# A change to a kernel

A Trainium2 kernel in Tile. Each change is traced through the code before it is run; then its result is given, and at the end why.

## The inputs

From the reference program:

~~~python
D_MODEL = 1024
BATCH = 1
SEQ = 512
DEPTH = 2
BLOCK = 128
EPS = 1e-6
HEAD_DIM = 64
SB_HEADS = 8
SW_HEADS = 8
SW_KV_HEADS = 2
SW_GROUP = SW_HEADS // SW_KV_HEADS
WINDOW = 128
SB_WIDTH = SB_HEADS * HEAD_DIM
SW_Q_WIDTH = SW_HEADS * HEAD_DIM
SW_KV_WIDTH = SW_KV_HEADS * HEAD_DIM
EVEN_SPLITS = [SB_WIDTH, SB_WIDTH, SB_WIDTH, SW_Q_WIDTH, SW_KV_WIDTH, SW_KV_WIDTH]
EVEN_IN_WIDTH = sum(EVEN_SPLITS)
EVEN_OUT_WIDTH = SB_WIDTH + SW_Q_WIDTH
REL_BUCKETS = 32
REL_MAX_DIST = 128
MLA_HEADS = 16
MLA_NOPE_DIM = 64
MLA_ROPE_DIM = 32
MLA_V_DIM = 64
MLA_Q_RANK = 384
MLA_KV_RANK = 256
MLA_DOWN_WIDTH = MLA_Q_RANK + MLA_KV_RANK + MLA_ROPE_DIM
ROPE_THETA = 10000.0
FFN_HIDDEN = -(-8 * D_MODEL // (3 * 256)) * 256
N_EVEN = (DEPTH + 1) // 2
N_ODD = DEPTH // 2
F32 = jnp.float32
DEPTH_2 = 1
MIX_DIM = D_MODEL
RWKV_HEADS = 8
RWKV_HEAD_DIM = 64
RWKV_DIM = RWKV_HEADS * RWKV_HEAD_DIM
LORA_W = 64
LORA_A = 64
LORA_G = 128
DIFF_HEADS = 4
DIFF_HEAD_DIM = 64
Q_BLOCK = 128
def setup_inputs(seed=0):
    out = dict(first_inputs(seed))
    for name, value in second_inputs(seed + 1).items():
        if name != "x":
            out[name + "_2"] = value
    return out
def setup_inputs(seed=0):
    import zlib
    import numpy as np
    out = dict(_drawn_inputs(seed))
    spreads = {}
    factors = {'even_sinks': 2.958,
     'mla_q_norm': 8.0,
     'mla_kv_norm': 7.014,
     'k_k_2': 8.0,
     'ln_x_b_2': 5.959,
     'lambda_q1_2': 4.301,
     'lambda_k1_2': 4.157,
     'lambda_q2_2': 5.789,
     'conv_b_2': 3.486}
    for name, (base, spread) in spreads.items():
        noise = np.random.default_rng([zlib.crc32(name.encode()), seed]).standard_normal(out[name].shape)
        drawn = base * np.exp(spread * noise) if base else spread * noise
        out[name] = __import__('jax').numpy.asarray(drawn.astype(out[name].dtype))
    for name, factor in factors.items():
        out[name] = (out[name] * factor).astype(out[name].dtype)
    return out
~~~

## The kernel

This version passes the check below. Parts that the changes do not touch are left out, as marked.

~~~python
import math
from contextlib import ExitStack
import numpy as np
import concourse.bass as bass
import concourse.tile as tile
from concourse import mybir
F32 = mybir.dt.float32
F32R = mybir.dt.float32r
I32 = mybir.dt.int32
AF = mybir.ActivationFunctionType
ALU = mybir.AluOpType
AX = mybir.AxisListType
# ... lines 13 to 15 left out
D = 1024
NT = 8
FF = 2816
NF = 22
# ... lines 20 to 30 left out
class Edge:
    def __init__(self, net):
        self.net, self.qs = net, [[], []]
        self.sums = net.pb[3].tile([128, S], F32, tag="p", name="sums")
# ... lines 35 to 45 left out
    def norm(self, i):
        net, nc, tt = self.net, self.net.nc, slice(2 * i, 2 * i + 2)
        n = len(self.qs[i])
        for j, q in enumerate(self.qs[i]):
            for t in (2 * i, 2 * i + 1):
                nc.tensor.matmul(self.sums[:, t:t + 1], q[:, t * 128:t * 128 + 128], net.ones[:, 0:1],
                                 start=j == 0 and t == 2 * i, stop=j == n - 1, skip_group_check=True)
        v = net.sm.tile([128, 2], F32, tag="v4", name="v4", bufs=4)
        nc.vector.tensor_scalar(out=v, in0=self.sums[:, tt], scalar1=1.0 / D, scalar2=1e-6, op0=ALU.mult, op1=ALU.add)
        col = net.rsqrt(v, [128, 2], "r4", EDGE)
        nc.vector.tensor_tensor(out=self.dg[:, tt, :], in0=net.ident.unsqueeze(1).to_broadcast([128, 2, 128]),
                                in1=col.unsqueeze(2).to_broadcast([128, 2, 128]), op=ALU.mult)
    def spread(self, i):
        nc = self.net.nc
        ps = self.sums[:, 256:512]
        nc.tensor.matmul(ps, self.net.ones, self.dg[:, 2 * i:2 * i + 2, :].rearrange("p a b -> p (a b)"), start=True, stop=True)
        nc.scalar.copy(out=self.r[:, HALVES[i]], in_=ps)
class Net:
    def __init__(self, tc, A, stack, dbg=None):
# ... lines 65 to 69 left out
        self.xp = stack.enter_context(tc.tile_pool(name="xp", bufs=1))
        self.sm = stack.enter_context(tc.tile_pool(name="sm", bufs=2))
        self.wk = stack.enter_context(tc.tile_pool(name="wk", bufs=2))
# ... lines 73 to 82 left out
    def gap(self, stack, name, at, to, side="left"):
        n = (to - at) % 128 // 4
        if n:
            p_ = stack.enter_context(self.tc.tile_pool(name=name, bufs=1, side=side))
# ... lines 87 to 98 left out
    def trig(self):
        nc = self.nc
        pos = self.xp.tile([128, S], I32, tag="xh0", name="posi")
# ... lines 102 to 108 left out
        v.tensor_scalar(out=a, in0=a, scalar1=self.col("freq"), scalar2=None, op0=ALU.mult)
# ... lines 110 to 120 left out
        v.tensor_scalar(out=n, in0=n, scalar1=self.col("rot_b"), scalar2=self.col("rot_c"), op0=ALU.mult, op1=ALU.add)
        yield
        v.scalar_tensor_tensor(out=a, in0=a, scalar=self.col("rot_a"), in1=n, op0=ALU.mult, op1=ALU.add)
# ... lines 124 to 127 left out
    def col(self, name, k=0, n=1):
        o = CV[name] + k
        return self.cv[:, o:o + n]
# ... lines 131 to 133 left out
    def pool(self, stack, name, bufs=1, space=None):
        kw = {"reuse_waits": "tile"} if space is None else {"space": space}
        return stack.enter_context(self.tc.tile_pool(name=name, bufs=bufs, **kw))
    def chunk(self, ap, eng=None, raw=None, parts=None):
# ... lines 138 to 141 left out
        hi, lo = parts or [self.wp.tile([128, 1024], F32R, tag=n_, name=n_, bufs=2) for n_ in ("whi", "wlo")]
# ... lines 143 to 202 left out
    def bcast(self, psp, col, name, tag="r"):
        nc = self.nc
        dg = self.sm.tile([128, 4, 128], F32, tag="dg", name="dg", bufs=1)
        nc.vector.tensor_tensor(out=dg, in0=self.ident.unsqueeze(1).to_broadcast([128, 4, 128]),
                                in1=col.unsqueeze(2).to_broadcast([128, 4, 128]), op=ALU.mult)
# ... lines 208 to 215 left out
    def rms(self, psp, dim, eps, name, tag="r"):
# ... lines 217 to 222 left out
        col = self.rsqrt(v, [128, 4], "r4", FAST[0])
        return col, self.bcast(psp, col, name, tag)
    def xsplit(self, gname, tag="x"):
        xh = [self.xp.tile([128, S], F32R, tag=f"{tag}h{k}", name=f"xh{k}") for k in range(NT)]
        xl = [self.xp.tile([128, S], F32R, tag=f"{tag}l{k}", name=f"xl{k}") for k in range(NT)]
        for k in range(NT):
            self.prep(k, self.x[k], self.col(gname, k), xh[k], xl[k])
        return xh, xl
    def even_attn(self):
        nc, A = self.nc, self.A
        with ExitStack() as st:
# ... lines 234 to 246 left out
            col, rbc = self.rms(pa, D, 1e-6, "rbc", "a")
            va = pp.tile([128, 4, 512], F32, name="va")
            vb = pp.tile([128, 4, 128], F32, name="vb")
            pss = [p_.tile([128, S], F32, tag=n_, name="psv") for p_, n_ in ((pz, "s"), (pz, "s"), (pz, "s"), (pg, "g"))]
            self.dense_tok(pss, [A["w_va"][c] for c in range(4)], 512, xh, xl, self.early)
            for t in range(4):
                nc.scalar.activation(out=va[:, t, :], in_=pss[t], func=AF.Copy, scale=col[:, t:t + 1])
# ... lines 254 to 266 left out
            def keys(wap, pool, tag):
# ... lines 268 to 276 left out
            def qk(p):
                q = queries(A["w_qka"][2 * p], 0.125, "a")
                return list(zip(q, keys(A["w_qka"][2 * p + 1], w2, "a")))
# ... lines 280 to 297 left out
            nc.vector.tensor_scalar(out=self.nsink, in0=self.col("sink", 0, 8), scalar1=-1.0, scalar2=None, op0=ALU.mult)
            x = qk(0)
            sb_pair(0, x)
            kb = keys(A["w_kb"][0], pp, "b")
# ... lines 302 to 311 left out
            xs, ys, late = {}, {0: y}, [read]
            for o_ in ORD.split():
# ... lines 314 to 316 left out
                elif o_[0] == "q":
                    ys[p] = queries(A["w_qb"][p], -0.125, "b")
                elif o_[0] == "b":
                    sb_pair(p, xs[p], o_[2:])
                else:
                    if late:
                        late.pop()(self.mark)
# ... lines 324 to 329 left out
    def sb_head(self, qk, tri, v, po, pz, w2):
# ... lines 331 to 333 left out
        (qq, ql), (kk, kh) = qk
        later = []
        for kb in (3, 2, 1, 0):
# ... lines 337 to 340 left out
            mm(z, kh[:, c], ql[:, kb * 128:], start=False, stop=True, skip_group_check=True)
# ... lines 342 to 344 left out
            if kb == 2:
                self.mark = at.ins
# ... lines 347 to 362 left out
            for o, n2, parts2, ones2 in later:
                for part in parts2:
                    mm(z[:, n - n2:n], ones2, part, start=False, stop=True, skip_group_check=True)
            later.append((kb, n, parts, ws[1]))
# ... lines 367 to 372 left out
    def sw_bias(self, pp, w2, pa):
# ... lines 374 to 391 left out
        def read(mark):
            with self.tc.issue_after(mark):
                nc.scalar.dma_start(out=bias, in_=dv[:, :, 0:256])
        return bias, read
    def sw_head(self, h, q, k, vb, o, bias, pa, pb, w2):
# ... lines 397 to 413 left out
        nc.scalar.activation(out=st[:, 8:12], in_=st[:, 0:4], func=AF.Exp, bias=self.col("sink", h))
# ... lines 415 to 434 left out
    def project_out(self, banks, w, oh, ol, cut):
        v_, g_ = self.nc.vector, self.nc.gpsimd
# ... lines 437 to 443 left out
        with right, self.tc.tile_pool(name="po", bufs=1, side="right") as pw, self.tc.manual_schedule(engines={mybir.EngineType.PE}):
            n, ws, jobs = 1024 - 128 * cut, [], []
# ... lines 446 to 449 left out
            for i, c in enumerate(HALVES):
                for m in range(8):
                    p_, n_ = banks[(8 * i + m) % len(banks)]
                    ps = p_.tile([128, S], F32, tag=n_, name="pso")[:, 0:256]
                    if not i:
                        ws.append([pw.tile([128, n], F32R, name=f"w{j}{m}") for j in "hl"])
                        self.chunk(self.A[w][m][:, cut * 128:], g_ if m in PJL else None, None, ws[m])
                    jobs.append((m, ps))
# ... lines 458 to 460 left out
                    for m_, ps in jobs:
# ... lines 462 to 464 left out
                    jobs = []
# ... lines 466 to 470 left out
    def mla_attn(self):
        nc, A = self.nc, self.A
        with ExitStack() as st:
# ... lines 474 to 478 left out
            col, rbc = self.rms(pr, D, 1e-6, "rbc")
# ... lines 480 to 487 left out
            kh, kl = [[[pp.tile([128, S], F32R, name=f"k{n}{e}{i}") for i in range(2)] for e in range(2)] for n in "hl"]
            tab = [pp.tile([128, S], F32, name=f"tab{e}") for e in range(2)]
            def down(m):
                p_, n_ = next(places)
                ps = p_.tile([128, S], F32, tag=n_, name="psd")
# ... lines 493 to 495 left out
            def latent(ms, base, gname, dim, name):
                for i, m in enumerate(ms):
# ... lines 498 to 500 left out
                    self.prep(i, c, self.col(gname, i), ch[base + i], cl[base + i])
# ... lines 502 to 526 left out
            for i in range(2):
                nc.scalar.copy(out=ke[0][i][64:128], in_=psr[64:128])
                nc.scalar.copy(out=ke[1][i][0:64], in_=psr[0:64])
                for e in range(2):
                    r = slice(64 - 64 * e, 128 - 64 * e)
                    self.split(kh[e][i][r], kl[e][i][r], ke[e][i][r], nc.gpsimd)
            oh, ol = [[self.xp.tile([128, S], F32R, tag=f"x{n}{k}", name=f"o{n}{k}") for k in range(8)] for n in "hl"]
            kw = None
            for p in range(8):
# ... lines 536 to 541 left out
                kt = [(ke[e][p % 2], kh[e][p % 2], kl[e][p % 2]) for e in range(2)]
# ... lines 543 to 628 left out
    def ffn(self, i, edge):
        nc, A = self.nc, self.A
        v_, s_ = nc.vector, nc.scalar
        wg, wd = A[f"w_gu{i}"], A[f"w_dn{i}"]
        NP = NF // 2
        ET = mybir.EngineType
        with ExitStack() as st:
# ... lines 636 to 638 left out
            pw = st.enter_context(self.tc.tile_pool(name="ffr", bufs=1, side="right"))
            pg = self.banks(*FFB[i])
            place = lambda n: pp.tile([128, 4, 256], F32R if n != "y" else F32, tag="a", name=n, bufs=8)
            own = [(pp, f"t{j}") for j in range(12)] + [(self.xp, f"x{n}{k}") for k in range(8) for n in "hl"]
            own = iter(own + own[8:12])
            two = lambda t: t.rearrange("p (a b) -> p a b", a=2)
            def piece():
                p_, tag = next(own)
# ... lines 647 to 649 left out
            def scaled(q):
                c = HALVES[q // 2]
                for k in range(4):
                    kk = k + 4 * (q % 2)
                    v_.scalar_tensor_tensor(out=y[q][:, k, :], in0=self.x[kk][:, c], scalar=self.col(f"ffn_norm{i}", kk),
# ... lines 655 to 659 left out
            def term(n, x, z):
                t[n] = place("y")
                v_.tensor_sub(out=t[n], in0=x(), in1=z())
                T[n] = self.parts4(t[n], piece)
# ... lines 664 to 666 left out
            def load(b, p, tag=None):
                if p < NP:
# ... lines 669 to 683 left out
            def later(n, fn):
                due.setdefault(now[0] + n, []).append(fn)
            def bank(name):
                return pg.tile([128, S], F32, name=name)
            def pre_c(p):
                sm[p] = pw.tile([128, 1024], F32, tag="s", name="s", bufs=1)
                v_.tensor_add(out=sm[p], in0=raw[2, p], in1=raw[3, p])
# ... lines 691 to 716 left out
            def gated(out, gate, up):
                s_.activation(out=out, in_=gate, func=AF.Silu)
                later(1, lambda: v_.tensor_tensor(out=out, in0=out, in1=up, op=ALU.mult))
            def hidden(p):
                if p < NP - 1:
                    done[p] = place("ah"), place("al")
                else:
                    done[p] = [pw.tile([128, 4, 256], F32R, tag=f"r{b}", name="a", bufs=2) for b in (2, 3)]
                h, l = done[p]
                s_.copy(out=h[:, 0, :], in_=hq[p])
                s_.copy(out=h[:, 1:4, :], in_=hr[p])
                v_.tensor_sub(out=l[:, 0, :], in0=hq[p], in1=f(h[:, 0, :]))
                v_.tensor_sub(out=l[:, 1:4, :], in0=hr[p], in1=f(h[:, 1:4, :]))
            def first(p):
                hq[p] = w2.tile([128, 256], F32, tag="hq", name="hq", bufs=3)
                gated(hq[p], p1[p][:, 0:256], p1[p][:, 256:512])
            def others(p):
                hr[p] = w2.tile([128, 3, 256], F32, tag="hr", name="hr", bufs=1)
                gated(hr[p], cs[p][:, :, 0, :], cs[p][:, :, 1, :])
            def each(n):
                if n == 0:
                    hq[0] = w2.tile([128, 256], F32, tag="hq", name="hq", bufs=3)
                elif 0 not in hr:
                    hr[0] = w2.tile([128, 3, 256], F32, tag="hr", name="hr", bufs=1)
                gated(hr[0][:, n - 1, :] if n else hq[0], quads[n][:, 0:256], quads[n][:, 256:512])
            def run(job, p):
                if job == "q":
                    _, n, q, start = p
                    if start:
                        quads[n] = bank("c")
                    mm(quads[n], (job, p), q, start)
# ... lines 748 to 754 stand in the diff
                    s1[p] = w2.tile([128, S], F32, tag="s1", name="s1", bufs=3)
                    s_.copy(out=s1[p], in_=p1[p])
                elif job == "b":
                    mm(p1[p], (job, p), "B21", False)
                    later(1, lambda: first(p))
                elif job == "c":
                    pb[p] = bank("pb")
                    mm(pb[p], (job, p), "T1", True)
                    m5[p] = self.sm.tile([128, S], F32, tag="rq", name="m5", bufs=1)
                    s_.copy(out=m5[p], in_=pb[p])
                    later(1, lambda: v_.tensor_tensor(out=m5[p], in0=m5[p], in1=s1[p], op=ALU.add))
                elif job == "d":
                    pa[p] = bank("pa")
                    mm(pa[p], (job, p), "T2", True)
                    u[p] = w2.tile([128, S], F32, tag="u", name="u", bufs=1)
                    v_.tensor_tensor(out=u[p], in0=s1[p], in1=pa[p], op=ALU.add)
                elif job == "e":
                    mm(pb[p], (job, p), "B22", False)
                    cs[p] = w2.tile([128, 3, 2, 256], F32, tag="c", name="c", bufs=1)
                    v_.tensor_tensor(out=cs[p][:, 0], in0=two(u[p]), in1=two(pb[p]), op=ALU.add)
                elif job == "f":
                    mm(pa[p], (job, p), "T3", False)
                    v_.tensor_tensor(out=cs[p][:, 2], in0=two(m5[p]), in1=two(pa[p]), op=ALU.add)
                elif job == "g":
                    mm(pa[p], (job, p), "T4", False)
                    v_.tensor_tensor(out=cs[p][:, 1], in0=two(s1[p]), in1=two(pa[p]), op=ALU.add)
                    if p < NP - 1:
                        later(1, lambda: others(p))
                        later(3, lambda: hidden(p))
                    else:
                        others(p)
                        later(2, lambda: hidden(p))
                else:
                    r, m, x0, x1 = p
                    ps = bank("pd")
                    wh, wl = ws.pop((job, p))
                    flat = lambda t, e: t[:, 2 * e:2 * e + 2, :].rearrange("p a b -> p (a b)")
                    for x in range(x0, x1):
                        for e in range(2):
                            c = slice(256 * (x - x0) + 128 * e, 256 * (x - x0) + 128 * e + 128)
                            self.mm3(ps, wh[:, c], wl[:, c], flat(done[x][0], e), flat(done[x][1], e),
                                     x == x0 and e == 0, x == x1 - 1 and e == 1)
                    v_.tensor_tensor(out=self.x[m], in0=self.x[m], in1=ps, op=ALU.add)
            q = lambda b, n, t, start: ("q", (b, n, t, start))
            jobs = [q("A11", 0, "B11", True), q("A21", 2, "B11", True), ("a", 1), ("a", 2),
                    q("A12", 0, "B21", False), q("A22", 2, "B21", False), ("b", 1), ("b", 2),
                    q("A11", 1, "B12", True), q("A21", 3, "B12", True), q("A12", 1, "B22", False), q("A22", 3, "B22", False)]
            rounds = [(r, min(r + ROUND, NP)) for r in range(0, NP, ROUND)]
# ... lines 803 to 809 stand in the diff
                    if j == "D":
                        jobs.append(next(D))
                    elif j != "G":
                        jobs.append((j, p))
                    elif p > 1:
                        jobs.append(("g", p - 1))
            jobs.append(("g", NP - 1))
            jobs += list(D)
            down, dq, nd = {}, [(n, j) for n, j in enumerate(jobs) if j[0] == "D"], [0]
            split_at = {}
            def loads(n):
                while nd[0] < len(dq) and dq[nd[0]][0] <= n + 7 and (nd[0] < 3 or dq[nd[0] - 3][1] in split_at):
                    r, m, x0, x1 = dq[nd[0]][1][1]
# ... lines 823 to 833 stand in the diff
                    if j == "e":
# ... lines 835 to 842 stand in the diff
                raw[key or (b, p)] = r
                nc.sync.dma_start(out=r, in_=wg[p, b])
            fetch = {0: [lambda: block(1, 2, None, 3)], 1: [lambda: block(0, 0, None, 3, "A11")],
                     2: [lambda: load(0, 1), lambda: block(2, 0, None, 3, "A21"), lambda: load(2, 1), lambda: load(3, 1)],
                     5: [lambda: load(3, 2)], 9: [lambda: load(1, 1)], 10: [lambda: load(2, 2)]}
            with self.tc.manual_schedule(engines={ET.PE, ET.DVE, ET.Activation, ET.SP}):
                with self.tc.high_priority(HP):
                    block(0, 0, None, 3, "A11")
                    block(2, 0, None, 3, "A21")
                    block(0, 1, None, 3)
                    block(0, 2, 0, 1)
                    block(1, 0, 1, 1, "A12")
                    block(3, 0, 2, 2, "A22")
                    block(1, 1, 3, 2)
                    for n in range(2):
                        ahead(n)
                    quadrant("B11", 0)
                    quadrant("B21", 1)
                for n, (j, p) in enumerate(jobs):
                    now[0] = n
                    for fn in due.pop(n, []):
# ... lines 864 to 875 stand in the diff
                        for _ in range(2):
                            next(trig, None)
                        if p[1] == 6 and (not i or FAST[1]):
                            for _ in trig:
                                pass
                            self.tables()
                for n in sorted(due):
                    for fn in due[n]:
                        fn()
    def squares(self, k, src, c=slice(0, S), tag="acc"):
        nc = self.nc
        if k == 0:
            if c.start == 0:
                self.acc = self.sm.tile([128, S], F32, tag=tag, name="acc", bufs=1)
            nc.scalar.activation(out=self.acc[:, c], in_=src[:, c], func=AF.Square)
        else:
            t = self.wk.tile([128, S], F32, tag="sqt", name="sqt")[:, c]
            nc.scalar.activation(out=t, in_=src[:, c], func=AF.Square)
            return nc.gpsimd.tensor_add(out=self.acc[:, c], in0=self.acc[:, c], in1=t)
    def bridge(self, psp):
        nc = self.nc
        gg = self.sm.tile([128, 8], F32, name="gg", bufs=1)
        nc.vector.tensor_tensor(out=gg, in0=self.col("final_norm", 0, 8), in1=self.col("ln_pre", 0, 8), op=ALU.mult)
        xh = [self.xp.tile([128, S], F32R, tag=f"xh{k}", name=f"xh{k}") for k in range(NT)]
        xl = [self.xp.tile([128, S], F32R, tag=f"xl{k}", name=f"xl{k}") for k in range(NT)]
        acc2 = self.sm.tile([128, S], F32, tag="rq", name="acc2", bufs=1)
        for k in range(NT):
            self.prep(k, self.x[k], gg[:, k:k + 1], xh[k], xl[k])
            gf = self.col("final_norm", k)
# ... lines 905 to 923 left out
        def keep(ks):
            pin = self.tc.keep_in_program_order
            if ks[0] == 0:
                got["b"] = self.bcast(psp, got["rf"], "rkv")
                self.hsp = self.A["scratch"].tile([NT, 128, S], F32, tag="hsp", name="hsp", bufs=1)
            for k in ks:
                pin(nc.vector.scalar_tensor_tensor(out=self.x[k], in0=self.x[k], scalar=self.col("final_norm", k), in1=got["b"], op0=ALU.mult, op1=ALU.mult))
                if k:
                    pin(nc.scalar.dma_start(out=self.hsp[k - 1], in_=self.x[k - 1]))
            if k == 7:
                pin(nc.scalar.dma_start(out=self.hsp[7], in_=self.x[7]))
        return xh, xl, norms, keep
# ... lines 936 to 951 left out
    def block2_attn(self):
        nc, A = self.nc, self.A
        v_, g_, s_, t_ = nc.vector, nc.gpsimd, nc.scalar, nc.tensor
        with ExitStack() as st:
# ... lines 956 to 961 left out
            xh, xl, norms, keep = self.bridge(pr)
            c8 = pp.tile([128, 64], F32, name="c8")
            omm, oka, hw0, ha0 = c8[:, 0:14], c8[:, 14:18], c8[:, 18:22], c8[:, 22:26]
            v_.tensor_scalar(out=omm, in0=self.col("mu", 0, 14), scalar1=-1.0, scalar2=1.0, op0=ALU.mult, op1=ALU.add)
            v_.tensor_scalar(out=oka, in0=self.col("k_a", 0, 4), scalar1=-1.0, scalar2=1.0, op0=ALU.mult, op1=ALU.add)
            v_.tensor_scalar(out=hw0, in0=self.col("w_decay0", 0, 4), scalar1=0.5, scalar2=None, op0=ALU.mult)
            v_.tensor_scalar(out=ha0, in0=self.col("w_iclr0", 0, 4), scalar1=0.5, scalar2=None, op0=ALU.mult)
            sel2 = self.col("headsel", 0, 2)
            rks = c8[:, 32:40]
            for t in range(4):
                v_.tensor_scalar(out=rks[:, 2 * t:2 * t + 2], in0=sel2, scalar1=self.col("r_k", t), scalar2=None, op0=ALU.mult)
# ... lines 973 to 981 left out
            for i in range(2):
                g_.memset(pb[i][:, 0:1], 0.0)
                g_.memset(e2[i][:, :, 0:1], 1.0)
# ... lines 985 to 992 left out
            def bank(name="psr"):
                p_, n_ = banks[npb[0] % 4]
                npb[0] += 1
                return p_.tile([128, S], F32, tag=n_, name=name)
# ... lines 997 to 1000 left out
            def shift(m, out, ps):
# ... lines 1002 to 1004 left out
                v_.scalar_tensor_tensor(out=out, in0=b[:, 0:S], scalar=self.col("mu", m), in1=out, op0=ALU.mult, op1=ALU.add)
# ... lines 1006 to 1008 left out
            def decays(t):
                d = T[t]
                sw = d["sw"] = w2.tile([128, S], F32, tag="sw", name="sw")
                aa = d["aa"] = w2.tile([128, S], F32, tag="aa", name="aa")
                tc_ = slice(t * 128, t * 128 + 128)
                ps = pc.tile([128, S], F32, tag="c", name="psw")
                t_.matmul(ps, lora[0:64, tc_], wa[0:64], start=True, stop=True)
                self.sigmoid(sw, ps, hw0[:, t:t + 1])
                ps = pc.tile([128, S], F32, tag="c", name="psa")
                t_.matmul(ps, lora[64:128, tc_], wa[64:128], start=True, stop=True)
                self.sigmoid(aa, ps, ha0[:, t:t + 1])
                v_.tensor_tensor_scan(out=sw, data0=smask, data1=sw, initial=0.0, op0=ALU.mult, op1=ALU.add)
                E2 = d["E2"] = e2[t % 2]
                s_.activation(out=E2[:, :, 1:65], in_=sw.rearrange("p (c t) -> p c t", t=64), func=AF.Exp, scale=-DECAY)
                s_.activation(out=sw, in_=sw, func=AF.Exp, scale=DECAY)
                v_.tensor_copy(out=dcs[:, t, :], in_=E2[:, :, 64])
            def project(t, name, m, mid=None, bufs=2):
                T[t][name] = w2.tile([128, S], F32, tag=name, name=name, bufs=bufs)
                shifted(m + t, T[t][name], g_ if name in WP else None, mid)
            def norm1(t):
                d = T[t]
                kk = d["kk"] = w2.tile([128, S], F32, tag="kk", name="kk")
                s_.activation(out=kk, in_=d["k"], func=AF.Square, scale=self.col("k_k", t))
                pn = py.tile([128, S], F32, tag="y", name="pn")
                for b in range(4):
                    t_.matmul(pn[:, 2 * b:2 * b + 2], kk[:, b * 128:b * 128 + 128], sel2, start=True, stop=True)
                n2 = self.sm.tile([128, 8], F32, tag="n2", name="n2")
                v_.tensor_scalar(out=n2, in0=pn[:, 0:8], scalar1=1e-24, scalar2=None, op0=ALU.max)
                rn = self.rsqrt(n2, [128, 8], "rn")
                rnb = d["rnb"] = self.wk.tile([128, 4, 2, 64], F32, tag="sqt", name="rnb")
                s_.copy(out=rnb, in_=rn.rearrange("p (b e) -> p b e", e=2).unsqueeze(3).to_broadcast([128, 4, 2, 64]))
            def norm2(t):
                d = T[t]
                k, kk, aa, sw, r, E2 = (d[n_] for n_ in ("k", "kk", "aa", "sw", "r", "E2"))
                pn = py.tile([128, S], F32, tag="y", name="pnb")
                for b in range(4):
                    t_.matmul(pn[:, b * 128:b * 128 + 128], d["rnb"][:, b].rearrange("p e f -> p (e f)"), self.ident, start=True, stop=True)
                v_.scalar_tensor_tensor(out=kk, in0=k, scalar=self.col("k_k", t), in1=pn, op0=ALU.mult, op1=ALU.mult)
                art = ar[t].rearrange("p (c x) k -> p c (x k)", x=2)
# ... lines 1048 to 1060 stand in the diff
                bh = d["bh"] = w2.tile([128, 4, 2, 64], F32, tag="aa", name="bh")
                kh = d["kh"] = w2.tile([128, 4, 2, 64], F32, tag="kk", name="kh")
                dc = dcs[:, t, :].rearrange("p (c x) -> p c x", x=2).unsqueeze(3).to_broadcast([128, 4, 2, 64])
                B4 = B.rearrange("p c (x y) -> p c x y", y=64)
                for x in range(2):
                    g_.tensor_tensor(out=bh[:, :, 1 - x, :], in0=B4[:, :, x, :], in1=dc[:, :, x, :], op=ALU.mult)
                g_.tensor_tensor(out=kh, in0=K, in1=dc, op=ALU.mult)
                if t == 0:
                    self.dump("ar0", ar[0].rearrange("p c t -> p (c t)"))
                    self.dump("bk0", bk[0].rearrange("p c t -> p (c t)"))
            def turn(t, name):
                d, c = T[t], slice(t * 128, t * 128 + 128)
                src = d[name]
                if name != "v":
                    src = src.rearrange("p b x y -> p (b x y)")
                pt = pr.tile([128, 4, 128], F32, tag="r", name="pt")
                for b in range(4):
                    t_.transpose(pt[:, b, :], src[:, b * 128:b * 128 + 128], self.ident)
                if name == "v":
                    s_.copy(out=vt[:, :, c], in_=pt)
                    return
                for x in range(2):
                    h0 = slice(64 * (x ^ (name == "bh")), 64 * (x ^ (name == "bh")) + 64)
                    s_.copy(out=bkt[h0, x::2, c], in_=pt[h0])
            def bonus(t):
                pbon = pc.tile([128, 4, 2], F32, tag="c", name="pbon")
# ... lines 1087 to 1091 left out
            places = [[(self.xp, f"x{i}") for i in range(4)], [(self.xp, f"x{i}") for i in range(4, 8)],
                      [(w2, "k"), (w2, "r"), (w2, "sw"), (pp, "wa")], [(pp, "lora"), (w2, "k"), (w2, "r"), (w2, "sw")]]
            G = pp.tile([128, 64, 32], F32, tag="dv", name="G")[:, 0:32, :]
            def within(t, ii):
                for i in ii:
                    par, e = i // 2, i % 2
                    p_, n_ = ((pc, "c"), (pc, "c"), (py, "y"), (pc, "c"))[i]
                    ps = p_.tile([128, 4, 128], F32, tag=n_, name="pslm")
# ... lines 1100 to 1102 left out
                    p_, n_ = places[t][i]
                    l_ = lms[par, e, t] = p_.tile([128, 4, 128], F32, tag=n_, name="lms")
                    v_.tensor_tensor(out=l_, in0=ps, in1=lmask[:, par, :].unsqueeze(1).to_broadcast([128, 4, 128]), op=ALU.mult)
                    for b in range(2):
                        u = slice(64 - 64 * par + 32 * b, 96 - 64 * par + 32 * b)
                        src = l_[u, :, 64 - 64 * par + 32 * b:96 - 64 * par + 32 * b]
                        if b:
                            g_.tensor_scalar(out=G[u, 2 * t + e::8, :], in0=src, scalar1=1.0, scalar2=None, op0=ALU.mult)
                        else:
                            s_.copy(out=G[u, 2 * t + e::8, :], in_=src)
            dp = [(pp, f"d{i}") for i in range(4)] + [(w2, "aa"), (w2, "aa"), (w2, "kk"), (w2, "kk")]
            dq, dk = [None] * 4, [None] * 4
            def diff_qk(i, eng, mid=None):
                h, w = i // 2, (dq, dk)[i % 2]
                if i % 2 == 0:
                    for j, w_ in ((1, dk), (0, dq)):
                        p_, n_ = dp[i + j]
                        w_[h] = p_.tile([128, S], F32, tag=n_, name=f"dqk{i + j}")
                ps = bank("psd")
                self.dense(ps, [A["w_in2"][14 + i]], xh, xl, eng, mid)
                v_.scalar_tensor_tensor(out=w[h], in0=ps, scalar=1.0 if i % 2 else -0.125, in1=rbc, op0=ALU.mult, op1=ALU.mult)
            def diff_v(half):
                pss = [p_.tile([128, 2, 256], F32, tag=n_, name="psdv") for p_, n_ in ((pz, "s"), (ptp, "t"))]
                for c in range(2):
                    hi, lo = self.chunk(A["w_dv"][2 * half + c], g_)
                    for j in range(4):
                        k, cc = 4 * c + j, slice(j * 256, j * 256 + 256)
                        for t in range(4):
                            o, tb = pss[t // 2][:, t % 2, :], slice(t * 128, t * 128 + 128)
                            for i, (a, b) in enumerate(((xh, hi), (xh, lo), (xl, hi))):
                                t_.matmul(o, a[k][:, tb], b[:, cc], start=k == 0 and i == 0 and t % 2 == 0,
                                          stop=k == 7 and i == 2, skip_group_check=True)
                        if k < 7:
                            yield
                for t in range(4):
                    s_.activation(out=dv[:, t, half * 256:half * 256 + 256], in_=pss[t // 2][:, t % 2, :], func=AF.Copy, scale=rc[:, t:t + 1])
            def slot(t, i):
                for n_ in SLOTS[0 if t == 0 else 2 if t == 4 else 1][i].split():
                    n_, x = (n_ + ":").split(":")[:2]
                    if n_ in ("turn", "bonus", "within", "late"):
# ... lines 1143 to 1150 stand in the diff
                    else:
                        {"norm1": norm1, "norm2": norm2, "decays": decays}[n_](t)
            with self.tc.manual_schedule(engines={mybir.EngineType.PE}):
                first = [bank(), bank()]
                ws = [self.chunk(A["w_in2"][m]) for m in range(2)]
                for ks in (range(7), (7,)):
                    for ps, (hi, lo) in zip(first, ws):
                        for k in ks:
                            c = slice(k * 128, k * 128 + 128)
                            self.mm3(ps, hi[:, c], lo[:, c], xh[k], xl[k], k == 0, k == 7)
                rc = norms()
                kr = [bank(), bank()]
                self.dense(kr[0], [A["w_in2"][6]], xh, xl)
                rbc = self.bcast(pr, rc, "rbc")
                shift(0, wa, first[0])
                s_.activation(out=wa[0:64], in_=wa[0:64], func=AF.Tanh)
                shift(1, gl, first[1])
                self.sigmoid(gl, gl, 0.0)
                for t in range(5):
                    for i, (name, m) in enumerate((("k", 6), ("r", 2), ("v", 10))):
                        steps = (lambda: slot(t, 2 * i)), (lambda: slot(t, 2 * i + 1))
                        if t == 0 and i < 2:
                            T[t][name] = w2.tile([128, S], F32, tag=name, name=name)
                            if i:
                                self.dense(kr[i], [A["w_in2"][m]], xh, xl, None, steps[0])
                            shift(m, T[t][name], kr[i])
                        elif t < 4:
# ... lines 1178 to 1186 left out
                for i in range(4, 8):
                    diff_qk(i, g_)
# ... lines 1189 to 1192 left out
            xs2, uv2, bv2, y2 = [pp.tile([128, 1056], F32, tag=f"bk{i}", name=n_)[:, 0:1024].rearrange("p (a b) -> p a b", a=2) for i, n_ in enumerate(("xs", "uv", "bv", "yy"))]
            yv = lambda t, c: t[:, c % 2, :].rearrange("p (h v) -> p h v", v=64)
            zero = pp.tile([128, S], F32R, tag="zq", name="zero")
            g_.tensor_scalar(out=zero.rearrange("p (a b) -> p a b", a=4), in0=self.ident.unsqueeze(1).to_broadcast([128, 4, 128]),
# ... lines 1197 to 1200 left out
            def rest():
# ... lines 1202 to 1205 left out
                for i in range(2):
                    S2.append(self.xp.tile([128, 4, 2, 64], F32, tag=f"xh{i}", name=f"S{i}"))
                    g_.memset(S2[i], 0.0)
# ... lines 1209 to 1211 left out
            def head_done(h):
                p_, n_ = dp[2 * h + 1]
                mh[4 + h] = p_.tile([128, S], F32R, tag=n_, name=f"mh{4 + h}")
                p_, n_ = dp[2 * h - 2] if h else (w2, "v")
                ml[4 + h] = p_.tile([128, S], F32R, tag=n_, name=f"ml{4 + h}", bufs=None if h else 1)
                self.split(mh[4 + h], ml[4 + h], dq[h])
            work = self.diff_heads(dq, dk, dv, dist2, lam, take, ptp, head_done)
            fill = lambda n, of=work: [next(of, None) for _ in range(n)]
            banks = {}
            def chunk_in(c):
                cp, par = c // 2, c % 2
                U, V = E[1 - par], E[par]
                p_, n_ = ((pr, "r"), (py, "y"))[c % 2]
                b = banks[c] = p_.tile([128, 512], F32, tag=n_, name="pxy")
# ... lines 1226 to 1229 left out
            def chunk_out(c):
# ... lines 1231 to 1235 left out
                if par:
                    bv, y = yv(bv2, cp), yv(y2, cp)
                    g_.tensor_tensor(out=bv, in0=vt[:, cp, :].rearrange("p (h v) -> p h v", v=64),
                                     in1=bon[:, cp, :].unsqueeze(2).to_broadcast([128, 8, 64]), op=ALU.mult)
                    g_.tensor_tensor(out=y, in0=y, in1=bv, op=ALU.add)
                    self.group_norm(y)
            def norm_out(cp):
# ... lines 1243 to 1245 left out
                for t in range(4):
                    s_.activation(out=yr[t][:, cp * 128:cp * 128 + 128], in_=pt[:, t, :], func=AF.Identity,
                                  scale=self.col("ln_x_w", t), bias=self.col("ln_x_b", t))
# ... lines 1249 to 1255 left out
            with self.tc.manual_schedule(engines={mybir.EngineType.PE}):
                TT = [pp.tile([128, 4, 2, 64], F32, tag=n_, name="TT") for n_ in ("pb0", "pb1", "e20", "e21")]
                pm = pp.tile([128, 4, 8, 32], F32, tag="bk2", name="pm")
                half = [(64 - 64 * par, slice(64 - 64 * par, 96 - 64 * par), slice(96 - 64 * par, 128 - 64 * par)) for par in range(2)]
                for t in range(4):
                    for _, lo, hi in half:
                        g_.memset(TT[t][hi, :, :, 0:32], 0.0)
# ... lines 1263 to 1284 left out
                for c in range(8):
# ... lines 1286 to 1307 left out
                    if c < 7:
# ... lines 1309 to 1311 left out
                        for e in range(2):
# ... lines 1313 to 1315 left out
                            else:
                                old = S2[c % 2][E[e], :, e, :]
                                g_.tensor_tensor(out=new, in0=old, in1=dcs[E[e], :, c:c + 1].to_broadcast([64, 4, 64]), op=ALU.mult)
# ... lines 1319 to 1333 left out
            for t in range(4):
# ... lines 1335 to 1337 left out
                self.split(mh[t], ml[t], yr[t], g_ if t in SPL else v_)
# ... lines 1339 to 1346 left out
            def weights(m):
# ... lines 1348 to 1350 left out
                elif m in (3, 7):
# ... lines 1352 to 1360 left out
            def early():
                dvt = pp.tile([128, 2, 1024], F32R, tag="dv", name="wk")
                own = [None, None, [pp.tile([128, 1056], F32R, tag=f"bk{i}", name="wk")[:, 0:1024] for i in (2, 3)], (dvt[:, 0, :], dvt[:, 1, :])]
                ws.extend(self.chunk(A["w_gu2"][m], None, None, own[m]) for m in range(NFIRST))
# ... lines 1365 to 1374 left out
            self.post(self.take, product, mh, ml, "ln_post", lambda m: mo[m // 2][:, m % 2, :], 2, weights,
                      lambda k, c: self.prep(k, self.x[k], self.col("ln_ffn_pre", k), xh[k], xl[k], c, "rkv"), early, after)
        return xh, xl, first
    def post(self, take, product, yh, yl, gname, spare, nh, kept, then, early=lambda: None, after=lambda i, mid: mid()):
# ... lines 1379 to 1381 left out
        for m in range(8 - nh):
# ... lines 1383 to 1386 left out
            nc.scalar.activation(out=mo[m], in_=ps, func=AF.Copy, scale=self.col(gname, m))
# ... lines 1388 to 1393 left out
        sums = take("n")
# ... lines 1395 to 1401 left out
        def half(i, at={}):
            c, qs, n = halves[i], [sq], 0
            for m, w in zip(range(8 - nh, 8), ws):
# ... lines 1405 to 1412 left out
                nc.scalar.activation(out=mo[m][:, c], in_=ps, func=AF.Copy, scale=self.col(gname, m))
                qs.append(q)
            return qs
        def norm(i, qs):
            tt = slice(2 * i, 2 * i + 2)
            for j, q in enumerate(qs):
                for t in (2 * i, 2 * i + 1):
                    nc.tensor.matmul(sums[:, t:t + 1], q[:, t * 128:t * 128 + 128], self.ones[:, 0:1],
                                     start=j == 0 and t == 2 * i, stop=j == nh, skip_group_check=True)
            v = self.sm.tile([128, 2], F32, tag="v4", name="v4", bufs=4)
            nc.vector.tensor_scalar(out=v, in0=sums[:, tt], scalar1=1.0 / D, scalar2=1e-6, op0=ALU.mult, op1=ALU.add)
            col = self.rsqrt(v, [128, 2], "r4", FAST[3])
            nc.vector.tensor_tensor(out=dg[:, tt, :], in0=self.ident.unsqueeze(1).to_broadcast([128, 2, 128]),
                                    in1=col.unsqueeze(2).to_broadcast([128, 2, 128]), op=ALU.mult)
# ... lines 1427 to 1453 left out
        v_ = self.nc.vector
# ... lines 1455 to 1496 left out
    def diff_heads(self, dq, dk, dv, dist2, lam, take, pt, done):
        nc = self.nc
        n4 = [(h, b) for h in range(4) for b in BORD[h]]
        sc, ws, po, sums, late = {}, {}, {}, {}, []
# ... lines 1501 to 1503 left out
        def squares(h):
            e = self.sm.tile([128, 4], F32, tag="deps", name="deps")
            nc.vector.scalar_tensor_tensor(out=e, in0=sums[h], scalar=1e-5 / (1.0 - LAM_INIT) ** 2, in1=sums[h], op0=ALU.mult, op1=ALU.mult)
            v4, _ = self.meansq(pt, 128 * (1.0 - LAM_INIT) ** 2, e, "t")
            r = self.rsqrt(v4, [128, 4], "r4", FAST[2])
            late.append((2, lambda: norm(h, r)))
        def norm(h, r):
            rb = self.bcast(pt, r, "rq", "t")
            nc.vector.scalar_tensor_tensor(out=dq[h], in0=dq[h], scalar=self.col("subln"), in1=rb, op0=ALU.mult, op1=ALU.mult)
            done(h)
        for i in range(16 + LAG[1]):
            if i < 16:
                h, b = n4[i]
                n = 128 * b + 128
                if i % 4 == 0:
                    sums[h] = self.sm.tile([128, 4], F32, tag="dsum", name="dsum")
                sb = sums[h][:, b:b + 1]
# ... lines 1521 to 1532 left out
            if j >= 0:
# ... lines 1534 to 1537 left out
                if j % 4 == 3:
# ... lines 1539 to 1541 left out
                    late.append((1, lambda h=h: squares(h)))
                yield
            due, late[:] = [g for n, g in late if n == 0], [(n - 1, g) for n, g in late if n]
            for g in due:
                g()
        while late:
            late.pop(0)[1]()
            yield
    def conv_ffn(self, xh, xl, first, out):
        nc, A = self.nc, self.A
        with ExitStack() as st:
            pp = self.pool(st, "cf", 1)
            w2 = self.pool(st, "cfw", 2)
            col, rbc = self.rms(self.last, D, 1e-6, "rq", "t")
# ... lines 1556 to 1622 left out
def tiles(w, cols=None):
    K, M = w.shape
    return np.ascontiguousarray(w.reshape(K // 128, 128, M // 128, 128).transpose(2, 1, 0, 3).reshape(M // 128, 128, K))
def ktiles(w, n):
    K, M = w.shape
    return np.ascontiguousarray(w.reshape(K // (128 * n), n, 128, M).transpose(0, 2, 1, 3).reshape(K // (128 * n), 128, n * M))
# ... lines 1629 to 1632 left out
def layout(I):
    I = {k: np.asarray(v) for k, v in I.items()}
# ... lines 1635 to 1675 left out
    sw = (r32 + 16) % 32
    o["w_mdn"] = tiles(wd[:, np.concatenate([384 + np.arange(256), 640 + np.concatenate([r32, sw, r32, sw]), np.arange(384)])])
    uq = I["mla_w_uq"][0]
    n64 = np.arange(64)
    rot = np.concatenate([64 + r32, 64 + sw])
# ... lines 1681 to 1708 left out
    vec("k_a", I["k_a_2"][0])
# ... lines 1710 to 1746 left out
    r0 = np.maximum(rel, 1).astype(np.float32)
# ... lines 1748 to 1758 left out
EDGE = 1
TPL = (4,)
AHEAD = 3
PJL = ()
PJN = (1, 3)
ATN = (0, 1)
ROUND = 3
EB = (2, 2, 1, 1, 7)
VF = (3, 2, 2, 2)
WARM = (13,)[0]
MG = (1, 0, 2, 3, 3)
PLACES = (0, 0, 1, 1, 0, 0)
FFB = ((0, 0, 1, 1, 1, 2, 2), (0, 0, 1, 1, 1, 2, 2))
NAT = (3, 9, 2)
NFIRST = (4,)[0]
OORD = (0, 1, 5, 6, 2, 3, 4)
KORD = (4, 5, 6, 0, 1, 2, 3, 7)
TAIL = (1,)
U = (0, 1, 2, 3)
V = (3, 2, 1, 0)
BORD = (U, U, U, U)
MKL = (1, 1)
MQL = (1, 1)
ORD = 'k1 b1 s0 k2 q1 k3 s1 q2 b2 b3 q3 s2 s3'
DONE = [4, 0, 1, 5, 2, 3, 6, 7]
ON_DVE = (11, 15)
SPL = (2, 3)
# ... lines 1786 to 1793 stand in the diff
FAST = (0, 0, 0, 1)
POOL = (1, 3, 5, 7)
def build(tc, A, out):
    with ExitStack() as st:
        A["scratch"] = st.enter_context(tc.tile_pool(name="scratch", bufs=2, space=DRAM))
        net = Net(tc, A, st)
        net.ffn(0, net.even_attn())
        net.ffn(1, net.mla_attn())
        net.conv_ffn(*net.block2_attn(), out)
def kernel(**inputs):
    import concourse.bacc as bacc
    from concourse.bass_utils import run_bass_kernel_spmd
    nc = bacc.Bacc("TRN2", target_bir_lowering=False, num_devices=1)
    arrays = layout(inputs)
    A = {n: nc.dram_tensor(n, a.shape, mybir.dt.from_np(a.dtype), kind="ExternalInput").ap() for n, a in arrays.items()}
    out = nc.dram_tensor("outT", (NT, 128, S), F32, kind="ExternalOutput").ap()
    with tile.TileContext(nc, schedule_with_timeline_sim=True) as tc:
        build(tc, A, out)
    r = run_bass_kernel_spmd(nc, [arrays], core_ids=[0])
    return np.ascontiguousarray(r.results[0]["outT"].reshape(D, S).T).reshape(1, S, D)
~~~

## The check

Each version is built for the chip and then run in the instruction-level simulator with its race detector on. The run must end, and the outputs must be finite and agree with the reference within bounds. A version can fail by a data race, a semaphore race, a deadlock, NaN or inf, wrong values, a read of memory that it has not written, or a refusal by the build. The simulator fills memory that was never written with NaN and refuses most reads of bytes that still belong to an earlier tile. Tile gives a tile its slot at its first write; tiles of one tag take their slots in the order in which the code first writes them, while other ready work may be reordered; a deadlock over slots is found when the kernel is built.

## Change 1, to the kernel above

~~~diff
--- before.py
+++ after.py
@@ -748,7 +748,7 @@
                     if not start:
                         later(1, lambda: each(n))
                         if n == 3:
-                            later(3, lambda: hidden(0))
+                            later(6, lambda: hidden(0))
                 elif job == "a":
                     p1[p] = bank("p1")
                     mm(p1[p], (job, p), "B11", True)
@@ -803,7 +803,7 @@
             D = iter([("D", (r, m, *r_)) for r, r_ in enumerate(rounds) for m in range(8)])
             for p in range(1, NP):
                 if p < 3:
-                    order = "cGdef"
+                    order = "cdGef"
                 else:
                     order = ("acGdbefDD", "aDcGDdDbeDf", "aDcDGdbef")[p % ROUND]
                 for j in order:
@@ -823,11 +823,11 @@
                     t = down[r, m, x0, x1] = early()
                     nc.sync.dma_start(out=t[:, :256 * (x1 - x0)], in_=wd[m][:, 256 * x0:256 * x1])
                     nd[0] += 1
-            def ahead(n):
+            def ahead(n, sums=True):
                 if n < len(jobs):
                     split(*jobs[n])
                     split_at[jobs[n]] = n
-                if n + 1 < len(jobs):
+                if n + 1 < len(jobs) and sums:
                     j, p = jobs[n + 1]
                     if j == "c":
                         pre_c(p)
@@ -835,8 +835,8 @@
                         pre_e(p)
             also = {0: [lambda: edge.norm(1)], 1: [lambda: edge.spread(1)]}
             turn = {2: lambda: quadrant("B12", 2), 3: lambda: quadrant("B22", 3),
-                    4: lambda: term("T1", lambda: y[2], lambda: y[0]), 6: lambda: term("T2", lambda: y[3], lambda: t["T1"]),
-                    8: lambda: term("T3", lambda: y[3], lambda: y[2]), 13: lambda: term("T4", lambda: y[1], lambda: t["T2"])}
+                    5: lambda: term("T1", lambda: y[2], lambda: y[0]), 7: lambda: term("T2", lambda: y[3], lambda: t["T1"]),
+                    9: lambda: term("T3", lambda: y[3], lambda: y[2]), 16: lambda: term("T4", lambda: y[1], lambda: t["T2"])}
             trig = self.trig() if i == 0 else iter(())
             def block(b, p, tag, n, key=None):
                 r = early() if tag is None else pw.tile([128, 1024], F32, tag=f"r{tag}", name="r", bufs=n)
@@ -864,12 +864,14 @@
                         fn()
                     for fn in fetch.get(n, []):
                         fn()
-                    ahead(n + 2)
+                    ahead(n + 2, n != 13)
                     if n > 4:
                         loads(n)
                     if n in turn:
                         turn[n]()
                     run(j, p)
+                    if n == 13:
+                        pre_c(2)
                     for fn in also.get(n, []):
                         fn()
                     if j == "D" and p[0] == len(rounds) - 1:
@@ -1048,13 +1050,13 @@
                 v_.scalar_tensor_tensor(out=art[:, :, 64:192].rearrange("p c (x k) -> p c x k", x=2), in0=kk.rearrange("p (c x t) -> p c x t", x=2, t=64),
                                         scalar=-1.0, in1=E2[:, :, 0:64].rearrange("p (c x) t -> p c x t", x=2), op0=ALU.mult, op1=ALU.mult)
                 v_.tensor_tensor(out=kk, in0=kk, in1=aa, op=ALU.mult)
-                g_.tensor_scalar(out=aa, in0=aa, scalar1=self.col("k_a", t), scalar2=oka[:, t:t + 1], op0=ALU.mult, op1=ALU.add)
+                v_.tensor_scalar(out=aa, in0=aa, scalar1=self.col("k_a", t), scalar2=oka[:, t:t + 1], op0=ALU.mult, op1=ALU.add)
                 v_.tensor_tensor(out=k, in0=k, in1=aa, op=ALU.mult)
                 bkv = bk[t]
                 B = bkv[:, :, 64:192]
                 K = bkv.rearrange("p c (x y) -> p c x y", y=64)[:, :, 0::3, :]
                 v_.tensor_tensor(out=B, in0=kk.rearrange("p (c t) -> p c t", t=128), in1=sw.rearrange("p (c t) -> p c t", t=128), op=ALU.mult)
-                v_.tensor_tensor(out=K, in0=k.rearrange("p (c x t) -> p c x t", x=2, t=64), in1=sw.rearrange("p (c x t) -> p c x t", x=2, t=64), op=ALU.mult)
+                self.keys = v_.tensor_tensor(out=K, in0=k.rearrange("p (c x t) -> p c x t", x=2, t=64), in1=sw.rearrange("p (c x t) -> p c x t", x=2, t=64), op=ALU.mult).ins
                 v_.tensor_tensor(out=art.rearrange("p c (x k) -> p c x k", k=64)[:, :, 0::3, :], in0=r.rearrange("p (c x t) -> p c x t", x=2, t=64),
                                  in1=E2[:, :, 1:65].rearrange("p (c x) t -> p c x t", x=2), op=ALU.mult)
                 g_.tensor_tensor(out=r, in0=r, in1=k, op=ALU.mult)
@@ -1143,8 +1145,14 @@
                         {"turn": lambda: turn(t - 1, x), "bonus": lambda: bonus(t - 1), "late": lambda: norm2(t - 1),
                          "within": lambda: within(t - 1, [int(x)])}[n_]()
                     elif n_ == "keep":
-                        if t < 2:
+                        if t == 0:
                             keep([int(c) for c in x])
+                        elif t == 1:
+                            with self.tc.issue_after(self.keys):
+                                keep([int(c) for c in x])
+                    elif n_ == "own":
+                        if t == 1:
+                            decays(t)
                     elif n_ == "next":
                         if t < 3:
                             decays(t + 1)
@@ -1786,8 +1794,8 @@
 FILLS = (2, 2, 1, 6, 6, 0, 0)
 LAG = (2, 3)
 WP = ()
-SLOTS = [["", "", "", "", "norm1 decays", "next keep:01"],
-         ["late keep:2", "turn:v keep:3", "keep:4", "within:0 within:1 norm1 keep:5", "turn:bh bonus keep:6", "next turn:kh within:2 within:3 keep:7"],
+SLOTS = [["", "", "", "", "norm1 decays", "keep:01"],
+         ["late keep:2", "turn:v own keep:3", "keep:4", "within:0 within:1 norm1 keep:5", "turn:bh bonus keep:6", "next turn:kh within:2 within:3 keep:7"],
          ["late", "turn:v", "", "within:0 within:1", "within:2 within:3 bonus", "turn:bh turn:kh"]]
 CUT = (5, 5)
 NEWT = 1
~~~

### Trace

1. The diff, in order.
 - `hidden(0)` delayed from `later(3` to `later(6`: tiles `ah`/`al`, tag "a", 8 bufs; reads `hq[0]`, `hr[0]`.
 - Job order for p = 1, 2 from "cGdef" to "cdGef": PSUM `pa`, `pb`; SBUF `u`, `cs`, `hr`.
 - `ahead` gains `sums`; it is false at n = 13, and `pre_c(2)` follows `run` there: tag "s", 1 buf.
 - `turn` terms move from 4, 6, 8, 13 to 5, 7, 9, 16: tag "a" and the `piece()` tags.
 - `norm2`: one op from gpsimd to vector; `self.keys` is recorded.
 - `slot`: `keep` at t == 1 sits under `issue_after(self.keys)`; new word `own`.
 - `SLOTS`: `next` leaves t = 0, and `own` enters t = 1.

2. Job numbers. The fixed list gives 0 to 11: q, q, a1, a2, q, q, b1, b2, and four q. At p = 1, G adds nothing because of `elif p > 1`. Before the change: c1 12, d1 13, e1 14, f1 15, c2 16, g1 17, d2 18, e2 19, f2 20. After it: c1 12, d1 13, e1 14, f1 15, c2 16, d2 17, g1 18, e2 19, f2 20. The new constant 13 is d1, and `ahead(15)` there would have called `pre_c(2)` for job 16, so the constants agree with this numbering.

3. `hidden(0)`. It is registered in job 11 (`n == 3`, not `start`), so it runs at 17. Does it still come after every term in tag "a"? First writes are y0 to y3, T1 at 5, T2 at 7, T3 at 9 and T4 at 16, which makes eight; then `ah` and `al` at 17. T4 is the last printed reader of `y[1]` (`lambda: y[1]`), and it precedes 17. The order of first writes matches the old one (T4 at 13, `hidden` at 14). `hr[0]` is read at 17, before any `hr[1]`. This closes.

4. Terms against their users. T1 at 5 feeds c1 at 12; T2 at 7 feeds d1 at 13; T3 at 9 feeds f1 at 15; T4 at 16 feeds g1 at 18. `own + own[8:12]` gives 12 + 16 + 4 = 32 pieces. At four pieces each, T4 takes the tags of pieces 8 to 11 again, which are B12's. B12 is read by jobs 8 and 9, before 16. The order of `next(own)` is unchanged.

5. `pre_c(2)` after job 13. Its split is `ahead(16)`, called at n = 14, so the sum precedes its reader. `pre_e(2)` comes from `ahead(18)` at n = 16, after d2's split at n = 15. The body of `split`, with any reload it emits, is left out and is not judged.

6. `pa` with d2 before g1. `pa[2] = bank("pa")` is first written at 17, while `pa[1]` is still accumulated at 18 by `mm(pa[p], (job, p), "T4", False)`. Can the two be live at once? That depends on how `self.banks(*FFB[i])` hands out its banks, which is left out. With a rotation over seven banks they differ; with a single bank for the name, the PE queue would stall. This stays undecided.

7. `u`, one buffer. `u[2]` is written at 17, and `u[1]` was last read by e1 at 14. It closes.

8. `cs`, one buffer: `cs[p] = w2.tile([128, 3, 2, 256], F32, tag="c", name="c", bufs=1)`, made in job e and written there by `v_.tensor_tensor(out=cs[p][:, 0]...)`. Who reads `cs[1]` last, and at which n? Job g1 writes `cs[1][:, 1]` and registers `later(1, lambda: others(p))`. `others(1)` calls `gated(hr[p], cs[p][:, :, 0, :], cs[p][:, :, 1, :])`. That issues Silu on the Scalar engine and registers another `later(1, ...)` for the multiply, which reads `cs[1][:, :, 1, :]` on the Vector engine.
 - Old numbers: g1 at 17; `others(1)` at the start of 18; the multiply at the start of 19, since `due.pop(n, [])` runs before `run(j, p)`; then e2 at 19 writes `cs[2]`. Last read, then first write, with no job to spare.
 - New numbers: g1 at 18; `others(1)` at the start of 19 with `now[0] = 19`, so the multiply is filed under 20; then `run` of e2 at 19 issues the first write of `cs[2]`; the multiply is issued at the start of 20.

9. Is that order binding? The loop stands under `manual_schedule(engines={ET.PE, ET.DVE, ET.Activation, ET.SP})`, so Vector instructions keep the code's order, and the Trainium skill's PSUM page states that the VectorE queue is strict FIFO. `cs[2]` can get its only slot when all accessors of `cs[1]` are finished, among them the multiply of job 20. That multiply stands behind the add of e2 on the same queue. The add waits for the slot, the slot for the multiply, and the multiply for the add. The cycle needs no timing.

10. Could another tile or slot break it? The tag has `bufs=1` and is named "c" in `w2`; the bank named "c" comes from `pg`, a different allocator. Both accesses are Vector instructions issued inside the manual block. `p < NP - 1` is 1 < 10, so `others` takes the delayed branch.

11. Later rounds for comparison. "acGdbefDD" has d and b between g and e: g at k, `others` at k + 1, the multiply at k + 2, e at k + 3. "aDcGDdDbeDf" leaves more room, and "aDcDGdbef" has d and b between as well. Only p = 2 has e directly after G.

12. `norm2`'s op on the Vector engine: operands `aa`, `col("k_a")` and `oka` are SBUF tiles, with [128, 1] scalars, a legal form; between its neighbours `kk*aa` and `k*aa` its order follows from tile dependencies.

13. `self.keys`: at t = 1, "late keep:2" calls `norm2(0)` first, so the name exists before `issue_after`. All keeps at t == 1 come later in the code, so the edge points backward.

14. `decays`: t = 0 at slot 4; t = 1 by `own`; t = 2 by `next` at t = 1; t = 3 by `next` at t = 2. Each runs once. Tag "aa" now has first writes aa0, bh0, aa1, aa2. aa1 takes aa0's slot after `norm2(0)`; aa2 takes bh0's after "turn:bh" in slot 4. `norm1(1)` reads only `k`. Nothing remains open here.

15. Weighing. The block2 hunks and the terms close on printed lines. The `pa` question rests on lines left out. The `cs` slot is met first and on every schedule: in the first `ffn`, job 19's add needs a slot that an instruction behind it on the same in-order queue must free. The forecast is a deadlock over the slot, to be found when the kernel is built.

Verdict before the run: it deadlocks (chance of passing: 4 in 100).

### Result

The version deadlocked.

~~~text
DeadlockException: Deadlock detected!
Tile posi_5863 (needed by I-5864, InstDMACopy from kernel.py::102) is waiting for a slot of tag 'xh0' of pool 'xp' (bufs=1); all of that tag's slots are held by t_2666.
Tile r_3274 (needed by I-3275, InstDMACopy from kernel.py::675) is waiting for a slot of tag 'r0' of pool 'ffr' (bufs=1); all of that tag's slots are held by r_3061.
Tile c_3265 (needed by I-3266, InstTensorTensor from kernel.py::774) is waiting for a slot of tag 'c' (without tag= or offset=, a tile's tag is its name) of pool 'ffw' (bufs=1); all of that tag's slots are held by c_3087.
If the tiles on a line above must be live at the same time, raise bufs= for their tag or give some of them another tag.
  line 1818, in kernel: with tile.TileContext(nc, schedule_with_timeline_sim=True) as tc:
~~~

## Trying a fix

Steps 8 and 9 found this: at line 774, c_3265 is cs[2], and c_3087 is cs[1], holding tag 'c' with bufs=1. Calling others(1) in job 18 files its multiply under 19, before e2. The posi_5863 and r_3274 waits are likely consequences.

~~~diff
--- before.py
+++ after.py
@@ -780,5 +780,8 @@
                     v_.tensor_tensor(out=cs[p][:, 1], in0=two(s1[p]), in1=two(pa[p]), op=ALU.add)
                     if p < NP - 1:
-                        later(1, lambda: others(p))
+                        if p == 1:
+                            others(p)
+                        else:
+                            later(1, lambda: others(p))
                         later(3, lambda: hidden(p))
                     else:
~~~

Silu of others(1) now follows g1's add in job 18, and its multiply opens job 19 ahead of e2's add, so cs[1] can be released. hr[0] is read by hidden(0) at 17 and hr[1] by hidden(1) at 21, so one hr buffer suffices. The vector queue reaching e2 suggests that the pa banks hold. Left-out loads behind r_3274 and the later block2 slots may still hide a second fault. Chance of passing: 77 in 100.

The patched version passed the check.

The run confirms that filing the multiply one job earlier cures the slot cycle in the simulator's check; the patched version was not run on a chip. The patch gives up the job of delay between g1's add and the Silu, for p = 1 only. Returning "cdGef" to "cGdef" would also put the multiply before e2's add, but it takes back a line of the change and was not run. The forecast's reading of the `pa` banks rested on left-out lines; no run tested a hunk alone.

## Why change 1 failed

What decides the case is one slot under tag "c" and a pinned Vector order: the last read of the old tile has to be issued before the first write of the next. Both come from the printed lines, `bufs=1` and `ET.DVE` in `manual_schedule`. Before the change, "cGdef" put d2 between g1 and e2, so the multiply was due at the start of job 19, just before e2's add.

On a chip. The build stops while the instructions are being ordered, so no program exists and nothing reaches a chip.

The trace in hindsight. Steps 8 and 9 decided it, and they hold. Steps 5 and 6 left doubts that rest on left-out lines (`split`, `self.banks`). The patched version keeps d2 before g1 and `pre_c(2)` after job 13, so its run settles both doubts for the check.

To carry over. When jobs are reordered in a kernel with delayed follow-ups on a pinned queue, recount for every tag the job at which the last delayed read of a tile is issued, chained delays included, against the job that first writes the tile that needs its slot: the next tile of the tag with one buffer, a later one with more.
